# A change to a kernel

A Trainium2 kernel in raw Bass for eight cores. Each change is traced through the code before it is run; then its result is given, and at the end why.

## The inputs

From the reference program:

~~~python
D_MODEL = 1024
BATCH = 1
SEQ = 1024
DEPTH = 1
CHUNK = 64
PLE_DIM = 256
RET_HEADS = 4
RET_QK_DIM = 64
RET_V_DIM = 128
RET_ROT_BASE = 10000.0
ATT_Q_HEADS = 8
ATT_KV_HEADS = 2
ATT_HEAD_DIM = 64
WINDOW = 128
WINDOW_CHUNKS = WINDOW // CHUNK
ROPE_THETA = 500000.0
ROPE_DIM = ATT_HEAD_DIM // 4
D_FF = 2816
CONV_WIDTH = 3
LN_EPS = 1e-5
RMS_EPS = 1e-6
NEG_INF = -1e30
ALPHA = (2.0 * DEPTH) ** 0.25
BETA = (8.0 * DEPTH) ** -0.25
RET_Q_W = RET_HEADS * RET_QK_DIM
RET_V_W = RET_HEADS * RET_V_DIM
ATT_Q_W = ATT_Q_HEADS * ATT_HEAD_DIM
ATT_KV_W = ATT_KV_HEADS * ATT_HEAD_DIM
IN_WIDTHS = (RET_Q_W, RET_Q_W, RET_V_W, RET_V_W, ATT_Q_W, ATT_KV_W, ATT_KV_W)
IN_SCALES = (1.0, 1.0, BETA, 1.0, 1.0, 1.0, BETA)
IN_SPLITS = tuple(int(s) for s in np.cumsum(IN_WIDTHS)[:-1])
IN_COLS = sum(IN_WIDTHS)
MIX_WIDTH = RET_V_W + ATT_Q_W
kernel_name = "hybrid_retention_swa_sink_layer"
_drawn_inputs = setup_inputs
def setup_inputs(seed: int = 0) -> dict:
    key = jax.random.key(seed)
    ks = jax.random.split(key, 16)
    def nrm(k, shape, scale):
        return jax.random.normal(k, shape, jnp.float32) * scale
    x = nrm(ks[0], (BATCH, SEQ, D_MODEL), 1.0)
    p = nrm(ks[1], (DEPTH, BATCH, SEQ, PLE_DIM), 1.0)
    positions = (jax.random.randint(ks[2], (BATCH, 1), 0, 4096, jnp.int32)
                 + jnp.arange(SEQ, dtype=jnp.int32)[None, :])
    col_scale = jnp.concatenate([jnp.full((w,), s, jnp.float32) for w, s in zip(IN_WIDTHS, IN_SCALES)])
    w_in = nrm(ks[3], (DEPTH, D_MODEL, IN_COLS), D_MODEL ** -0.5) * col_scale
    w_out = nrm(ks[4], (DEPTH, MIX_WIDTH, D_MODEL), MIX_WIDTH ** -0.5 * BETA)
    attn_sinks = nrm(ks[5], (DEPTH, ATT_Q_HEADS), 0.5)
    ln1_g = 1.0 + nrm(ks[6], (DEPTH, D_MODEL), 0.02)
    ln1_b = nrm(ks[7], (DEPTH, D_MODEL), 0.02)
    w_up = nrm(ks[8], (DEPTH, D_MODEL, 2 * D_FF), D_MODEL ** -0.5)
    conv_w = nrm(ks[9], (DEPTH, CONV_WIDTH, 2 * D_FF), CONV_WIDTH ** -0.5)
    conv_b = nrm(ks[10], (DEPTH, 2 * D_FF), 0.02)
    w_down = nrm(ks[11], (DEPTH, D_FF, D_MODEL), D_FF ** -0.5 * BETA)
    ln2_g = 1.0 + nrm(ks[12], (DEPTH, D_MODEL), 0.02)
    ln2_b = nrm(ks[13], (DEPTH, D_MODEL), 0.02)
    w_ple_gate = nrm(ks[14], (DEPTH, D_MODEL, D_MODEL), D_MODEL ** -0.5)
    w_ple_proj = nrm(ks[15], (DEPTH, PLE_DIM, D_MODEL), PLE_DIM ** -0.5)
    return {"x": x, "p": p, "positions": positions, "w_in": w_in, "w_out": w_out,
            "attn_sinks": attn_sinks, "ln1_g": ln1_g, "ln1_b": ln1_b, "w_up": w_up,
            "conv_w": conv_w, "conv_b": conv_b, "w_down": w_down, "ln2_g": ln2_g,
            "ln2_b": ln2_b, "w_ple_gate": w_ple_gate, "w_ple_proj": w_ple_proj}
def setup_inputs(seed=0):
    import zlib
    import numpy as np
    out = dict(_drawn_inputs(seed))
    spreads = {}
    factors = {'attn_sinks': 8.0,
     'ln1_g': 2.9,
     'ln1_b': 3.079,
     'conv_b': 7.234,
     'ln2_g': 3.214,
     'ln2_b': 3.055}
    for name, (base, spread) in spreads.items():
        noise = np.random.default_rng([zlib.crc32(name.encode()), seed]).standard_normal(out[name].shape)
        drawn = base * np.exp(spread * noise) if base else spread * noise
        out[name] = __import__('jax').numpy.asarray(drawn.astype(out[name].dtype))
    for name, factor in factors.items():
        out[name] = (out[name] * factor).astype(out[name].dtype)
    return out
~~~

## The kernel

This version passes the check below. Parts that the changes do not touch are left out, as marked.

~~~python
import itertools
import numpy as np
import concourse.bass as bass
from concourse import mybir
from contextlib import ExitStack
P = 128
CORES = 8
TOKENS = 1024
MODEL = 1024
NK = MODEL // P
CHUNK = 64
RET_HEADS, RET_QK, RET_V = 4, 64, 128
PAIRS = RET_HEADS // 2
Q_HEADS, KV_HEADS, HEAD = 8, 2, 64
GROUP = Q_HEADS // KV_HEADS
FF = 2816
NF = FF // P
ROPE_DIM = HEAD // 4
HALF_R, HALF_A = RET_QK // 2, ROPE_DIM // 2
ALPHA = 2.0 ** 0.25
LN_EPS, RMS_EPS = 1e-5, 1e-6
HALO = 2
QW = P + HALO
WIN = 2 * P
Q0 = WIN - QW
PRE_T = TOKENS // P - 2
W = 512
MASKED = -1e30
WARM_UP = 8
ANGLE_MAGIC = 1.5 * 2.0 ** 23
TWO_PI = (6.28125, 1.9340515136718750e-3, 1.2551362e-6)
PI_BELOW = 3.1415925
EXCHANGE = [(d + HALF_A) % ROPE_DIM if d < ROPE_DIM else d for d in range(32)]
A_FREQ_R, A_FREQ_A, A_FREQ_PRE = 0, 1, 2
A_END = A_FREQ_PRE + HALF_R
B_QDEC = 0
B_KDEC = B_QDEC + PAIRS * QW
B_KDEC_PRE = B_KDEC + RET_HEADS
B_SDEC = B_KDEC_PRE + PRE_T * RET_HEADS
B_IDENT = B_SDEC + PAIRS
B_DECAY = B_IDENT + P
B_DECAY_H = B_DECAY + RET_HEADS * P
B_END = B_DECAY_H + RET_HEADS * HALO
C_PREV_MASK, C_HALO_KEEP = 0, 1
S_SINK, S_SINK_H, S_LN1 = 2, 6, 8
S_END = S_LN1 + 2 * NK
UNIT = 2048
SLOTS = 14
PREVIOUS = ["xT0", "xT1", "xT2", "x0", "x1", "x2"]
OTHERS = ["xw", "rk_hi", "x0_hi", "x1_hi", "x2_hi", "kx"]
GATES = 4
UNITS = ["rk", "xw", "rk_hi", "akv", "rq", "aq0", "aq1", "rg0", "rg1", "rv0", "rv1", "xT0", "xT1", "xT2", "x0", "x0_hi",
         "x1", "x1_hi", "x2", "x2_hi", "kx", "out3", "out0", "out1", "out2"]
LEAD = ["rk", "akv"]
LEAD_CUTS = (0, 1, 2, 4, 6, NK)
SLOT = {"akv": 0, "rq": 1, "aq0": 2, "aq1": 3, "rg0": 4, "rg1": 5, "xT0": 6, "xT1": 7, "rk": 8, "rv0": 9, "rv1": 10,
        "rk_hi": 11, "xw": 12, "xT2": 13, "x0": 0, "x1": 1, "x2": 2, "x0_hi": 3, "x1_hi": 4, "x2_hi": 5, "kx": 6, "out3": 7,
        "out0": 8, "out1": 11, "out2": 13}
TURNS = [4, 5, 1, 2, 0, 6, 9, 10, 8, 11]
GATE_HI = [12, 7, 13, 3]
_ffn = [f"up{f}" for f in range(NF)]
for _j in reversed(range(NF // 2)):
    _ffn.insert(2 * _j + 2, f"down{_j}")
GATE_PARTS = 4
GATE_FROM = 4
for _j in range(GATES):
    _ffn.insert(_ffn.index(f"up{GATE_FROM + 1 + _j * GATE_PARTS}") + 1, f"gate{_j}")
_ring = list(TURNS)
for _u in _ffn:
    SLOT[_u] = _ring.pop(0)
    if not _u.startswith("gate"):
        _ring.append(SLOT[_u])
UNITS += _ffn
SHARED = [u for u in UNITS if u not in PREVIOUS + OTHERS + LEAD] + ["ple"]
def build(nc, lead, xw, x_units, w_units, cst_a_in, cst_q_in, cst_b_in, small_in, pos_in, conv_in, ln2, pT_in, out):
    fp32, f32r = mybir.dt.float32, mybir.dt.float32r
    ALU, ACT, AX = mybir.AluOpType, mybir.ActivationFunctionType, mybir.AxisListType
    ctx = ExitStack()
    with ctx:
        offsets = {}
        place = {"next": nc.sbuf_base + (-nc.sbuf_base) % 64}
        def sb(name, shape, dt=fp32):
            t = nc.alloc_sbuf_tensor_at(name, [P] + list(shape), dt, offset=place["next"])
            offsets[t.name] = place["next"]
            size = 4 * int(np.prod(shape))
            place["next"] += size + (-size) % 32
            assert place["next"] <= nc.sbuf_top, name
            return t
        def over(name, first, shape, dt=fp32):
            return nc.alloc_sbuf_tensor_at(name, [P] + list(shape), dt, offset=offsets[first.name])
        def sem(name):
            return ctx.enter_context(nc.semaphore(name))
        slots = [sb(f"slot{j}", [UNIT]) for j in range(SLOTS)]
        parts = [over(f"part{j}", slots[j], [UNIT], f32r) for j in range(SLOTS)]
        rk_hi, rk_lo = parts[SLOT["rk_hi"]][:, :], parts[SLOT["rk"]][:, :]
        xT = slots[SLOT["xw"]][:, :].rearrange("p (k t) -> p k t", k=NK)
        cst_a, cst_b = sb("cst_a", [A_END]), sb("cst_b", [B_END])
        small = sb("small", [S_END])
        conv = sb("conv", [NF, 8])
        ones_rms, ones_ln, alpha_ident = sb("ones_rms", [P]), sb("ones_ln", [P]), sb("alpha_ident", [P])
        spare = sb("spare", [1])
        minus_half, eps_rms, eps_ln = sb("minus_half", [1]), sb("eps_rms", [1]), sb("eps_ln", [1])
        res, res_sq = sb("res", [NK, QW]), sb("res_sq", [NK, QW])
        mixT, hT = sb("mixT", [NK, QW]), sb("hT", [NK, QW])
        rstd1, bias_h, halo = sb("rstd1", [QW]), sb("bias_h", [NK]), sb("halo", [NK, HALO])
        newton = sb("newton", [QW])
        pT = sb("pT", [2, P])
        ple_w = over("ple_w", res, [UNIT])
        assert offsets[res.name] + 4 * UNIT <= offsets[mixT.name]
        x_hi = [over("x_hi0", res, [UNIT], f32r), over("x_hi1", mixT, [UNIT], f32r)]
        first_half = place["next"]
        xT2_hi = sb("xT2_hi", [UNIT], f32r)
        tall_hi = {"xT0": x_hi[0][:, :], "xT1": x_hi[1][:, :], "xT2": xT2_hi[:, :]}
        flat_hi = {f"x{j}": parts[SLOT[f"x{j}_hi"]][:, :] for j in range(3)}
        N_TRIG = 2 * WIN + PRE_T * HALF_R
        posi, pos = sb("posi", [WIN + PRE_T], mybir.dt.int32), sb("pos", [WIN + PRE_T])
# ... lines 117 to 127 left out
        k_pre = sb("k_pre", [PRE_T, RET_HEADS * RET_QK])
        k_hi = over("k_hi", rk_raw, [PRE_T, RET_HEADS * RET_QK], f32r)
        assert offsets[rk_raw.name] + 4 * PRE_T * RET_HEADS * RET_QK <= offsets[rkT.name]
        k_lo = over("k_lo", k_pre, [PRE_T, RET_HEADS * RET_QK], f32r)
        w_sums, w_sum, x_sum = over("w_sums", rq_rot, [4, NK]), over("w_sum", sin, [NK]), over("x_sum", by_sin, [QW])
        kx = slots[SLOT["kx"]][:, :].rearrange("p (k c) -> p k c", k=NK)
        hg = over("hg", k_pre, [NK, QW + 1])
        state_p, state_o = sb("state_p", [PAIRS, RET_V]), sb("state_o", [PAIRS, RET_V])
# ... lines 136 to 156 left out
        sig, o = sb("sig", [MODEL]), sb("o", [MODEL])
        assert max(place["next"], place["end"]) <= nc.sbuf_top
        gate_hi = [parts[j][:, :] for j in GATE_HI]
        ident = cst_b[:, B_IDENT:B_DECAY]
# ... lines 161 to 172 left out
        banks = [ctx.enter_context(nc.psum_tensor(f"bank{j}", [P, W], fp32)) for j in range(8)]
        def bank(j):
            return banks[j][:, :]
        U_BANK, D_BANK, T_BANK, GATE_BANK = ((6, 7), (0, 2)), (3, 1), (6, 7, 1, 2), (0, 3, 6)
        OUT_BANK, GROUPS = (0, 7, 6), (slice(0, 3), slice(3, 6), slice(6, NK))
        Z_TILES = (slice(0, 2), slice(2, 5), slice(5, NK))
        Z_LAST = Z_TILES[-1]
        PIECES = (slice(0, W), slice(W, 2 * W - P), slice(2 * W - P, 2 * W))
        def before(u):
            return next((v for v in reversed(UNITS[:UNITS.index(u)]) if SLOT[v] == SLOT[u]), None)
        landed = {u: sum(SLOT[v] == SLOT[u] and v not in OTHERS + LEAD for v in UNITS[:n + 1])
                  for n, u in enumerate(UNITS)}
        def unit(u, shape, buffer=slots):
            t = buffer[SLOT[u]][:, :]
            return t.rearrange("p (a b) -> p a b", a=shape[0]) if len(shape) == 2 else \
                t.rearrange("p (a b c) -> p a b c", a=shape[0], b=shape[1])
        unit_in = [sem(f"unit_in{j}") for j in range(SLOTS)]
        lead_in = {u: [sem(f"{u}_in{j}") for j in range(len(LEAD_CUTS) - 1)] for u in ("rk", "xw", "akv")}
        cst_a_s, cst_q_s, cst_b_s, pos_s, small_s, conv_s, pT_s, gains_s = (
            sem(n) for n in ("cst_a", "cst_q", "cst_b", "pos", "small", "conv", "pT", "gains"))
        out_s = sem("out")
        filled, alpha_s = sem("filled"), sem("alpha")
        angle_s, sine_s = sem("angle"), sem("sine")
        proj_rk, proj_ak, proj_rq, proj_aq, proj_v, proj_rg = (
            sem("proj_" + n) for n in ("rk", "ak", "rq", "aq", "v", "rg"))
        raw_rk, raw_ak, raw_rq, raw_aq = (sem("raw_" + n) for n in ("rk", "ak", "rq", "aq"))
        swap_rk, swap_rq = sem("swap_rk"), sem("swap_rq")
        rot_rk, rot_ak, rot_rq, rot_aq = (sem("rot_" + n) for n in ("rk", "ak", "rq", "aq"))
        v_s, v_even_s, silu_s = sem("v"), sem("v_even"), sem("silu")
        rk_hi_s, rk_lo_s, xT_lo_s, x_lo_s, x_hi_s = (
            sem(n) for n in ("rk_hi", "rk_lo", "xT_lo", "x_lo", "x_hi"))
        pre_proj, pre_read, pre_rot, k_hi_s, k_lo_s = (sem(n) for n in ("pre_proj", "pre_read", "pre_rot", "k_hi", "k_lo"))
        kprev_T, kprev_s = sem("kprev_T"), sem("kprev")
        r_score, r_decayed = sem("r_score"), sem("r_decayed")
        a_score, a_max, a_rest, a_exp, a_prob, a_pT, a_pT_s, a_y, a_mix = (
            sem("a_" + n) for n in ("score", "max", "rest", "exp", "prob", "pT", "pT_s", "y", "mix"))
        kx_done, kx_s, own_done, own_s, st_done, st_s = (
            sem(n) for n in ("kx_done", "kx", "own_done", "own", "st_done", "st"))
        r_y, r_sq, r_ms, r_rstd, r_mix = (sem("r_" + n) for n in ("y", "sq", "ms", "rstd", "mix"))
        o_done, r_added = sem("o_done"), sem("r_added")
        l_weights, l_mean, l_x, l_sq, l_var, l_rstd, l_z, l_h, l_halo = (
            sem("l_" + n) for n in ("weights", "mean", "x", "sq", "var", "rstd", "z", "h", "halo"))
        u_done, c_init, c_a, c_done, gelu_s, g_mul, g_hi_s, g_lo_s, down_hi_s, down_lo_s, d_done, d_half = (
            sem(n) for n in ("u_done", "c_init", "c_a", "c_done", "gelu", "g_mul", "g_hi", "g_lo", "down_hi", "down_lo",
                             "d_done", "d_half"))
        ple_s, l_hg, l_h_last, u0_s = (sem(n) for n in ("ple", "l_hg", "l_h_last", "u0"))
        ple_done, centred_d, centred_a = sem("ple_done"), sem("centred_d"), sem("centred_a")
        n_var, n_rstd, n_cg, n_h, n_T, n_hi, n_lo = (
            sem("n_" + n) for n in ("var", "rstd", "cg", "h", "T", "hi", "lo"))
        gate_hi_s, gate_lo_s = sem("gate_hi"), sem("gate_lo")
        gt_done, sig_s, gt_add = (sem(n) for n in ("gt_done", "sig", "gt_add"))
        dve_s, act_s = sem("dve"), sem("act")
        FILLS = 7
        GATE_TASKS = GATES * GATE_PARTS
        QUARTER = MODEL // 4
        def gate_part(q):
            return q // GATE_PARTS, slice(q % GATE_PARTS * (UNIT // GATE_PARTS),
                                          (q % GATE_PARTS + 1) * (UNIT // GATE_PARTS))
        def wait_unit(engine, u):
            engine.wait_ge(unit_in[SLOT[u]], 16 * landed[u])
        def lead_tile(u, j):
            a, b = LEAD_CUTS[j:j + 2]
            return slots[SLOT[u]][:, a * WIN:b * WIN]
        def lead_part(u, j):
            a, b = LEAD_CUTS[j:j + 2]
            flat, at = (xw, 0) if u == "xw" else (lead, LEAD.index(u) * P * UNIT)
            return flat[at + a * P * WIN:at + b * P * WIN].rearrange("(p c) -> p c", p=P)
        def last_use(u):
            kind = u.rstrip("0123456789")
            j = int(u[len(kind):] or 0)
            return {"rk": (pre_proj, PRE_T), "rk_hi": (pre_proj, PRE_T), "xw": (l_x, 1),
                    "akv": (proj_v, 1), "rq": (proj_rq, 1), "aq": (proj_aq, j + 1), "rg": (proj_rg, j + 1),
                    "rv": (st_done, 1), "kx": (st_done, 1),
                    "xT": (pre_proj, 2 * j + 2),
                    "x": (kx_done, NK), "x0_hi": (kx_done, NK), "x1_hi": (kx_done, NK), "x2_hi": (kx_done, NK),
                    "out": (o_done, (1, 2, 2, 3)[j % 4]),
                    "up": (u_done, 2 * j + 2), "down": (down_lo_s, 2 * j + 2)}[kind]
        block = ctx.enter_context(nc.Block())
        @block.sync
        def _(sp):
            def load(u):
                if before(u):
                    sp.wait_ge(*last_use(before(u)))
                src = x_units[PREVIOUS.index(u)] if u in PREVIOUS else w_units[SHARED.index(u)]
                sp.dma_start(slots[SLOT[u]][:, :], src).then_inc(unit_in[SLOT[u]], 16)
            for j in range(len(LEAD_CUTS) - 1):
                sp.dma_start(lead_tile("rk", j), lead_part("rk", j)).then_inc(lead_in["rk"][j], 16)
                if j % 2:
                    sp.dma_start(lead_tile("akv", j), lead_part("akv", j)).then_inc(lead_in["akv"][j], 16)
                if j == 2:
                    sp.dma_start(posi[:, :], pos_in).then_inc(pos_s, 16)
                    sp.dma_start(cst_a[:, :], cst_a_in).then_inc(cst_a_s, 16)
            load("rq")
            sp.dma_start(cst_b[:, 0:B_IDENT], cst_q_in).then_inc(cst_q_s, 16)
            for u in ("aq0", "aq1", "rg0", "rg1"):
                load(u)
            sp.dma_start(small[:, :], small_in).then_inc(small_s, 16)
            sp.dma_start(cst_b[:, B_IDENT:B_END], cst_b_in).then_inc(cst_b_s, 16)
            for u in UNITS[UNITS.index("rv0"):UNITS.index("kx")]:
                if u not in OTHERS:
                    load(u)
            sp.dma_start(pT[:, :, :], pT_in).then_inc(pT_s, 16)
            sp.dma_start(conv[:, :, :], conv_in).then_inc(conv_s, 16)
            for u in UNITS[UNITS.index("out3"):]:
                if u == f"up{NF // 2}":
                    sp.wait_ge(o_done, 3)
                    sp.dma_start(gains[:, :, :], ln2).then_inc(gains_s, 16)
                load(u)
            sp.wait_ge(l_var, 1)
            sp.wait_ge(l_h, Z_LAST.start)
            sp.wait_ge(l_h_last, 1)
            sp.dma_start(ple_w[:, :], w_units[SHARED.index("ple")]).then_inc(ple_s, 16)
            for n, cols in enumerate(PIECES):
                sp.wait_ge(gt_add, n + 1)
                sp.dma_start(out[:, cols], o[:, cols]).then_inc(out_s, 16)
            sp.wait_ge(out_s, 16 * len(PIECES))
        @block.tensor
        def _(pe):
            mm = nc.tensor.matmul
            def three(dst, a_hi, a_lo, b_hi, b_lo, first, last):
                mm(dst, a_hi, b_hi, start=first, stop=False)
                mm(dst, a_hi, b_lo, start=False, stop=False)
                return mm(dst, a_lo, b_hi, start=False, stop=last)
            def columns(dst, w, x):
                for k in range(NK):
                    last = mm(dst, w(k), x(k), start=k == 0, stop=k == NK - 1)
                return last
            def tokens(dst, x, w):
                for k in range(NK):
                    last = mm(dst, x(k), w(k), start=k == 0, stop=k == NK - 1)
                return last
            def window(k):
                return xT[:, k, :]
            def queries(k):
                return xT[:, k, Q0:WIN]
            pe.wait_ge(filled, 1)
            for _ in range(WARM_UP):
                mm(bank(6)[:, 0:P], ones_rms[:, :], ones_rms[:, :], start=True, stop=True)
            rk_w, akv_w = unit("rk", (NK, 256)), unit("akv", (NK, 256))
            RK_BANK = (0, 7)
            def lead_piece(u, k):
                if k in LEAD_CUTS:
                    pe.wait_ge(lead_in[u][LEAD_CUTS.index(k)], 16)
            for k in range(NK):
                lead_piece("rk", k)
                lead_piece("xw", k)
                for n in range(PAIRS):
                    last = mm(bank(RK_BANK[n])[:, 0:WIN], rk_w[:, k, n * P:(n + 1) * P], window(k), start=k == 0,
                              stop=k == NK - 1)
                    if k == NK - 1:
                        last.then_inc(proj_rk, 1)
                lead_piece("akv", k)
                last = mm(bank(1)[:, 0:WIN], akv_w[:, k, 0:P], window(k), start=k == 0, stop=k == NK - 1)
                if k == NK - 1:
                    last.then_inc(proj_ak, 1)
                for b in range(2):
                    last = mm(bank(2)[:, b * P:(b + 1) * P], xT[:, k, b * P:(b + 1) * P], akv_w[:, k, P:2 * P],
                              start=k == 0 and b == 0, stop=k == NK - 1 and b == 1, skip_group_check=True)
            last.then_inc(proj_v, 1)
            def project(u, dst, done):
                wait_unit(pe, u)
                w = unit(u, (NK, 256))
                for n in range(2):
                    last = columns(dst[:, n * QW:(n + 1) * QW], lambda k: w[:, k, n * P:(n + 1) * P], queries)
                last.then_inc(done, 1)
            project("rq", bank(4), proj_rq)
            project("aq0", bank(6), proj_aq)
            pe.wait_ge(raw_rk, 2)
            project("aq1", bank(7), proj_aq)
            project("rg0", bank(5), proj_rg)
            pe.wait_ge(raw_aq, 1)
            project("rg1", bank(6), proj_rg)
            pe.wait_ge(raw_rq, 1)
            def att_scores():
                pe.wait_ge(rot_aq, 2)
                pe.wait_ge(v_s, 1)
                for e in range(2):
                    dst = bank(1 + e).rearrange("p (c g k) -> p c g k", c=2, g=KV_HEADS)
                    runs = [(0, P, CHUNK), (CHUNK, CHUNK, CHUNK)] if e == 0 else [(0, P, P)]
                    for cp in range(2):
                        for at, key, size in runs:
                            last = mm(dst[:, cp, :, at:at + size],
                                      aqT[:, e, 2 * cp:2 * cp + 2, :].rearrange("p c i -> p (c i)"),
                                      akT[:, :, key:key + size], start=True, stop=True)
                    last.then_inc(a_score, 1)
                mm(bank(0)[0:GROUP * HALO, 0:2 * P].rearrange("p (g k) -> p g k", g=KV_HEADS),
                   aqT_h[:, :, :].rearrange("p c i -> p (c i)"), akT[:, :, 0:P], start=True, stop=True)\
                    .then_inc(a_score, 1)
            rv_w = [unit(f"rv{p}", (NK, 256)) for p in range(PAIRS)]
            for b in range(2):
                if b:
# ... lines 364 to 372 left out
            def transpose(dst, src, rows=P):
                return nc.tensor.transpose(dst, src, ident[0:rows, 0:rows])
# ... lines 375 to 385 left out
            PRE_BANK = (7, 0)
            for t in range(PRE_T):
                if t == 0:
                    pe.wait_ge(raw_aq, 2)
                    pe.wait_ge(rk_lo_s, 1)
                elif t == 1:
                    pe.wait_ge(a_exp, 3)
# ... lines 393 to 455 left out
            def retention_out(h):
                return bank(1 + h // 2)[:, (h % 2) * QW:(h % 2 + 1) * QW]
            def values_of(block, h):
                return rv[:, block, h * RET_V:(h + 1) * RET_V]
# ... lines 460 to 475 left out
            OUT_TILES = [range(g.start, g.stop) for g in GROUPS]
            def out_part(n, heads, first, last):
                for k in heads:
                    for m in OUT_TILES[n]:
                        w = unit(f"out{m // 2}", (NK, 256))
                        i = m - OUT_TILES[n][0]
                        ins = mm(bank(OUT_BANK[n])[:, i * QW:(i + 1) * QW], w[:, k, (m % 2) * P:(m % 2 + 1) * P],
                                 mixT[:, k, :], start=first and k == heads[0] and i == 0,
                                 stop=last and k == heads[-1] and m == OUT_TILES[n][-1], skip_group_check=True)
                return ins
# ... lines 486 to 544 left out
                def high(half):
                    cols = slice(half * W, (half + 1) * W)
                    mm(bank(D_BANK[half]), g_hi[:, f % 4, :], down_hi[:, f % 3, cols], start=f == 0, stop=False)
                    mm(bank(D_BANK[half]), g_hi[:, f % 4, :], down_lo[:, f % 3, cols], start=False, stop=False)
                    if f == 0:
                        pe.wait_ge(alpha_s, 1)
                        for k in range(4 * half, 4 * half + 4):
                            mm(bank(D_BANK[half])[:, (k % 4) * P:(k % 4 + 1) * P], hT[:, k, HALO:QW],
                               alpha_ident[:, :], start=False, stop=False)
                def low(half):
                    cols = slice(half * W, (half + 1) * W)
                    if half == 0:
                        pe.wait_ge(g_lo_s, f + 1)
                    return mm(bank(D_BANK[half]), g_lo[:, f % 4, :], down_hi[:, f % 3, cols], start=False,
                              stop=f == NF - 1)
# ... lines 560 to 573 left out
            def embed(parts):
                for q, k in parts:
                    dst = bank(4 + q // 2)[:, q % 2 * QUARTER:(q % 2 + 1) * QUARTER]
                    last = mm(dst, pT[:, k, :], ple_rows[:, k, q * QUARTER:(q + 1) * QUARTER], start=k == 0, stop=k == 1)
                return last
            EMBED = [(q, k) for q in range(4) for k in range(2)]
# ... lines 580 to 587 left out
            def turn(q):
                pe.wait_ge(n_h, q + 1)
                for i in range(2):
                    last = transpose(bank(T_BANK[q])[:, i * P:(i + 1) * P],
                                     h2[:, q * QUARTER + i * P:q * QUARTER + (i + 1) * P])
                last.then_inc(n_T, 1)
            def gate_columns(k, piece):
                return slice((k % 2) * MODEL + piece.start, (k % 2) * MODEL + piece.stop)
            def gate_high_rows(n, k):
                dst = bank(GATE_BANK[n])[:, 0:PIECES[n].stop - PIECES[n].start]
                cols = gate_columns(k, PIECES[n])
                if n == 0 and k % 2 == 0:
                    pe.wait_ge(n_hi, k // 2 + 1)
                mm(dst, h2T_hi[:, k, :], gate_hi[k // 2][:, cols], start=k == 0, stop=False)
                mm(dst, h2T_hi[:, k, :], parts[SLOT[f"gate{k // 2}"]][:, cols], start=False, stop=False)
            def gate_low_rows(n, k):
                dst = bank(GATE_BANK[n])[:, 0:PIECES[n].stop - PIECES[n].start]
                if n == 0 and k % 4 == 0:
                    pe.wait_ge(n_lo, k // 4 + 1)
                return mm(dst, h2T_lo[:, k, :], gate_hi[k // 2][:, gate_columns(k, PIECES[n])], start=False,
                          stop=k == NK - 1)
# ... lines 609 to 622 left out
            last.then_inc(gt_done, 1)
            for n in range(1, len(PIECES)):
                for k in range(NK):
                    gate_high_rows(n, k)
# ... lines 627 to 629 left out
        @block.scalar
        def _(act):
            A = nc.scalar.activation
            steps = {"n": 0}
            def copy(dst, src):
                return A(dst, src, ACT.Copy)
            def split_hi(dst, u):
                act.wait_ge(unit_in[SLOT[u]], 16 * landed[u])
                return copy(dst, slots[SLOT[u]][:, :])
            for j in range(len(LEAD_CUTS) - 1):
                act.dma_start(lead_tile("xw", j), lead_part("xw", j)).then_inc(lead_in["xw"][j], 16)
                if j % 2 == 0:
                    act.dma_start(lead_tile("akv", j), lead_part("akv", j)).then_inc(lead_in["akv"][j], 16)
            act.wait_ge(filled, 1)
            copy(newton[:, 0:P], ones_rms[:, :])
            def swap(dst, src, done):
                for at in (0, RET_QK):
                    for a, b in ((at, at + HALF_R), (at + HALF_R, at)):
                        act.dma_start(dst[a:a + HALF_R, :], src[b:b + HALF_R, :]).then_inc(done, 16)
            for j in range(len(LEAD_CUTS) - 1):
                act.wait_ge(lead_in["rk"][j], 16)
            copy(rk_hi, slots[SLOT["rk"]][:, :]).then_inc(rk_hi_s, 1)
            for n in range(PAIRS):
                act.wait_ge(proj_rk, n + 1)
                copy(rk_raw[:, n, :], bank((0, 7)[n])[:, 0:WIN]).then_inc(raw_rk, 1)
            act.wait_ge(proj_ak, 1)
            copy(ak_raw[:, :], bank(1)[:, 0:WIN]).then_inc(raw_ak, 1)
            act.wait_ge(proj_v, 1)
            copy(av[:, :, :].rearrange("p b e -> p (b e)"), bank(2)[:, 0:256]).then_inc(v_s, 1)
            act.wait_ge(raw_rk, 2)
            swap(rk_sw, rk_raw[:, :, :].rearrange("p n t -> p (n t)"), swap_rk)
# ... lines 661 to 663 left out
            act.wait_ge(proj_rq, 1)
            copy(rq_raw[:, :, :].rearrange("p n t -> p (n t)"), bank(4)[:, 0:2 * QW]).then_inc(raw_rq, 1)
            for j in range(2):
                act.wait_ge(proj_aq, j + 1)
                copy(aq_raw[:, 2 * j:2 * j + 2, :].rearrange("p n t -> p (n t)"), bank(6 + j)[:, 0:2 * QW])\
                    .then_inc(raw_aq, 1)
                if j == 0:
# ... lines 671 to 673 left out
            def tall_split(j):
                split_hi(tall_hi[f"xT{j}"], f"xT{j}").then_inc(x_hi_s, 1)
            tall_split(0)
            def flat_split(j):
                act.wait_ge(*last_use(before(f"x{j}_hi")))
                split_hi(flat_hi[f"x{j}"], f"x{j}").then_inc(x_hi_s, 1)
            def exps(n, src, dst, rows, blocks):
                act.wait_ge(a_max, n + 1)
                act.wait_ge(a_rest, n // 2 + 1)
                for b in range(blocks):
                    A(dst[0:rows, b, :], src[0:rows, b * P:(b + 1) * P], ACT.Exp, bias=stat[0:rows, n, 1, b:b + 1],
                      scale=HEAD ** -0.5, accum_out=stat[0:rows, n, 2, b:b + 1])
                A(stat[0:rows, n, 4, 0:blocks], stat[0:rows, n, 3, 0:blocks], ACT.Exp).then_inc(a_exp, 1)
# ... lines 687 to 691 left out
            act.wait_ge(proj_v, 2)
            copy(rv[:, 0, :], bank(3)).then_inc(v_s, 1)
            for j in range(2):
                flat_split(j)
            act.wait_ge(proj_v, 3)
            copy(rv[:, 1, :], bank(4)).then_inc(v_s, 1)
            flat_split(2)
            for j in range(2):
# ... lines 700 to 702 left out
            for e in range(2):
                act.wait_ge(a_pT, e + 1)
                copy(probsT[:, e, :, :].rearrange("p b q -> p (b q)"), bank(1 + e)).then_inc(a_pT_s, 1)
            act.wait_ge(a_pT, 3)
            copy(probsT_h[:, :, :].rearrange("p g q -> p (g q)"), bank(3)[:, 0:16]).then_inc(a_pT_s, 1)
            for t in range(PRE_T):
                act.wait_ge(pre_rot, t + 1)
                copy(k_hi[:, t, :], k_pre[:, t, :]).then_inc(k_hi_s, 1)
            act.wait_ge(a_y, 1)
            for e in range(2):
                copy(mixT[:, 4:8, HALO + e * CHUNK:HALO + (e + 1) * CHUNK],
                     bank(4)[:, e * 256:(e + 1) * 256].rearrange("p (c i) -> p c i", c=GROUP))
            copy(mixT[:, 4:8, 0:HALO], bank(5)[:, 0:8].rearrange("p (c i) -> p c i", c=GROUP)).then_inc(a_mix, 1)
            def take_kx(k):
                act.wait_ge(kx_done, k + 1)
                copy(kx[:, k, :], bank((7, 0)[k % 2])[:, 0:256]).then_inc(kx_s, 1)
            for k in range(NK):
                take_kx(k)
# ... lines 721 to 737 left out
            def rsqrt(y, v, eps):
                A(y, v, ACT.Ln, bias=eps).then_inc(act_s, 1)
                steps["n"] += 1
                act.wait_ge(act_s, steps["n"])
                return A(y, y, ACT.Exp, scale=-0.5)
# ... lines 743 to 752 left out
            for m in range(Z_LAST.start):
                act.wait_ge(l_z, 1 if m < Z_TILES[0].stop else 2)
                A(hT[:, m, HALO:QW], res[:, m, HALO:QW], ACT.Identity, bias=ln1_b[:, m:m + 1]).then_inc(l_h, 1)
            act.wait_ge(conv_s, 16)
            def down_split(f):
                if f % 2 == 0:
                    wait_unit(act, f"down{f // 2}")
                if f >= 3:
                    act.wait_ge(d_done, f - 2)
                copy(down_hi[:, f % 3, :], unit(f"down{f // 2}", (2, MODEL))[:, f % 2, :]).then_inc(down_hi_s, 1)
            def conv_first(f, part):
                if f == 0:
                    act.wait_ge(u0_s, part + 1)
                act.wait_ge(u_done, 2 * f + part + 1)
                if f >= 2 and part == 0:
                    act.wait_ge(g_mul, f - 1)
                par = conv[:, f, part * 4:part * 4 + 4]
                u = bank(U_BANK[f % 2][part]) if f else u0[:, part, :]
                A(conv_ab[:, f % 2, part, :], u[:, HALO:QW], ACT.Identity,
                  scale=par[:, 2:3], bias=par[:, 3:4]).then_inc(c_init, 1)
            def gate_high(q):
                j, cols = gate_part(q)
                wait_unit(act, f"gate{j}")
                copy(gate_hi[j][:, cols], slots[SLOT[f"gate{j}"]][:, cols]).then_inc(gate_hi_s, 1)
            down_split(0)
            for f in range(NF):
# ... lines 779 to 794 left out
        def _(dve):
            V = nc.vector
            steps = {"n": 0}
            def own(ins):
                ins.then_inc(dve_s, 1)
                steps["n"] += 1
            def settle():
                dve.wait_ge(dve_s, steps["n"])
            def split_lo(dst, src, hi):
                return V.tensor_tensor(dst, src, hi.bitcast(fp32), ALU.subtract)
            def unit_lo(u, hi):
                return split_lo(parts[SLOT[u]][:, :], slots[SLOT[u]][:, :], hi)
            dve.wait_ge(pos_s, 16)
            dve.wait_ge(cst_a_s, 16)
# ... lines 809 to 828 left out
            for part in TWO_PI:
                for turns in (turns_hi, turns_lo):
                    own(V.scalar_tensor_tensor(out=ang, in0=turns, scalar=-part, in1=ang, op0=ALU.mult, op1=ALU.add))
                    settle()
            own(V.tensor_scalar(ang, ang, PI_BELOW, -PI_BELOW, ALU.min, ALU.max))
            settle()
            V.tensor_copy(cos[:, :], ang).then_inc(angle_s, 1)
            dve.wait_ge(rk_hi_s, 1)
            dve.wait_ge(proj_rk, 2)
            split_lo(rk_lo, slots[SLOT["rk"]][:, :], rk_hi).then_inc(rk_lo_s, 1)
            dve.wait_ge(sine_s, 2)
            own(V.tensor_tensor(cos[:, :], cos[:, :], cos[:, :], ALU.mult))
            settle()
            own(V.tensor_scalar(cos[:, :], cos[:, :], -2.0, 1.0, ALU.mult, ALU.add))
            settle()
            def rotate(raw, swapped, trig, toks, n, products_read=None):
                if products_read is not None:
                    dve.wait_ge(*products_read)
                width = toks.stop - toks.start
# ... lines 848 to 864 left out
            def tables(view, c):
                shape = [P, PRE_T, RET_HEADS, HALF_R]
                return V.tensor_tensor(view, c.unsqueeze(2).to_broadcast(shape),
                                       k_decay_pre.unsqueeze(3).to_broadcast(shape), ALU.mult)
            for j in range(2):
                dve.wait_ge(raw_aq, j + 1)
                a, b = rotate(aq_raw[:, 2 * j:2 * j + 2, :], None, trig_a, slice(Q0, WIN), 2,
                              (rot_aq, 1) if j else (rot_ak, 1))
                V.tensor_tensor(aqT_h[:, 2 * j:2 * j + 2, :], a[:, :, 0:HALO], b[:, :, 0:HALO], ALU.add)
                for e in range(2):
# ... lines 875 to 892 left out
            def tall_lo(j):
                dve.wait_ge(x_hi_s, j + 1)
                unit_lo(f"xT{j}", tall_hi[f"xT{j}"]).then_inc(xT_lo_s, 1)
            def flat_lo(j):
                dve.wait_ge(x_hi_s, PRE_T // 2 + j + 1)
                unit_lo(f"x{j}", flat_hi[f"x{j}"]).then_inc(x_lo_s, 1)
            def row_max(n, scores, rows, blocks):
                own(V.reduce_max(stat[0:rows, n, 0, 0:blocks], scores[0:rows, :].rearrange("p (b k) -> p b k", k=P),
                                 AX.X))
            def both(j):
                return stat[:, 0:2, j, :], stat[0:GROUP * HALO, 2, j, 0:KV_HEADS]
            def att_max():
                sinks = sink.unsqueeze(1).to_broadcast([P, 2, 4]), sink_h
                for top, snk in zip(both(0), sinks):
                    own(V.scalar_tensor_tensor(out=top, in0=top, scalar=HEAD ** -0.5, in1=snk, op0=ALU.mult,
                                               op1=ALU.max))
                settle()
                for neg, top, count in zip(both(1), both(0), (2, 1)):
                    V.tensor_scalar(neg, top, -1.0, None, ALU.mult).then_inc(a_max, count)
                for rest, snk, top in zip(both(3), sinks, both(0)):
                    V.tensor_tensor(rest, snk, top, ALU.subtract).then_inc(a_rest, 1)
            def att_normalise(n, dst, rows, blocks):
                dve.wait_ge(a_exp, n + 1)
                total = stat[0:rows, n, 5, 0:blocks]
                own(V.tensor_tensor(total, stat[0:rows, n, 2, 0:blocks], stat[0:rows, n, 4, 0:blocks], ALU.add))
                settle()
                own(V.reciprocal(total, total))
                settle()
                V.tensor_tensor(dst, dst, total.unsqueeze(2).to_broadcast([rows, blocks, P]), ALU.mult)\
                    .then_inc(a_prob, 1)
# ... lines 923 to 942 left out
            def pre_lo(t):
                dve.wait_ge(k_hi_s, t + 1)
                split_lo(k_lo[:, t, :], k_pre[:, t, :], k_hi[:, t, :]).then_inc(k_lo_s, 1)
            for t in range(PRE_T):
                dve.wait_ge(pre_proj, t + 1)
# ... lines 948 to 976 left out
            def row_sums(j):
                wait_unit(dve, f"out{j}")
                own(V.reduce_sum(w_sums[:, j, :], unit(f"out{j}", (NK, 256)), AX.X))
# ... lines 980 to 1001 left out
            def refine(y, v, eps, tmp):
                own(V.scalar_tensor_tensor(out=tmp, in0=y, scalar=-0.5, in1=y, op0=ALU.mult, op1=ALU.mult))
                settle()
                own(V.scalar_tensor_tensor(out=tmp, in0=v, scalar=eps, in1=tmp, op0=ALU.add, op1=ALU.mult))
                settle()
                own(V.scalar_tensor_tensor(out=y, in0=tmp, scalar=1.5, in1=y, op0=ALU.add, op1=ALU.mult))
                settle()
# ... lines 1009 to 1025 left out
            def with_gain(n):
                tiles = GROUPS[n]
                shape = [P, tiles.stop - tiles.start, QW]
                dve.wait_ge(r_added, n + 1)
                V.tensor_tensor(hg[:, tiles, 0:QW], res[:, tiles, :], ln1_g[:, tiles].unsqueeze(2).to_broadcast(shape),
                                ALU.mult).then_inc(l_hg, 1)
# ... lines 1032 to 1043 left out
            def by_tile(x):
                return x.unsqueeze(2).to_broadcast([P, NK, HALO])
# ... lines 1046 to 1048 left out
            for n, tiles in enumerate(Z_TILES):
# ... lines 1050 to 1056 left out
                if n == 1:
                    settle()
                    V.tensor_tensor(hT[:, :, 0:HALO], halo[:, :, :], by_tile(bias_h[:, :]), ALU.add)\
                        .then_inc(l_halo, 1)
            dve.wait_ge(l_z, len(Z_TILES))
            V.tensor_tensor(hT[:, Z_LAST, HALO:QW], res[:, Z_LAST, HALO:QW],
                            ln1_b[:, Z_LAST].unsqueeze(2).to_broadcast([P, NK - Z_LAST.start, P]), ALU.add)\
# ... lines 1064 to 1077 left out
            def down_rest(f):
                dve.wait_ge(down_hi_s, f + 1)
                split_lo(down_lo[:, f % 3, :], unit(f"down{f // 2}", (2, MODEL))[:, f % 2, :], down_hi[:, f % 3, :])\
                    .then_inc(down_lo_s, 1)
            def conv_taps(f, part):
                dve.wait_ge(c_init, 2 * f + part + 1)
                par = conv[:, f, part * 4:part * 4 + 4]
                c = conv_ab[:, f % 2, part, :]
                for back in (1, 2):
                    u = (bank(U_BANK[f % 2][part]) if f else u0[:, part, :])[:, HALO - back:QW - back]
                    last = V.scalar_tensor_tensor(out=c, in0=u, scalar=par[:, 2 - back:3 - back], in1=c, op0=ALU.mult,
                                                  op1=ALU.add)
                    if back == 1:
                        own(last)
                        settle()
                last.then_inc((c_a, c_done)[part], 1)
            def gated(f):
# ... lines 1095 to 1104 left out
                dve.wait_ge(g_mul, f + 1)
                split_lo(g_lo[:, f % 4, :], g_ff[:, f % 2, :], g_hi[:, f % 4, :]).then_inc(g_lo_s, 1)
            def gate_low(q):
                j, cols = gate_part(q)
                dve.wait_ge(gate_hi_s, q + 1)
                split_lo(parts[SLOT[f"gate{j}"]][:, cols], slots[SLOT[f"gate{j}"]][:, cols], gate_hi[j][:, cols])\
                    .then_inc(gate_lo_s, 1)
# ... lines 1112 to 1155 left out
        def _(pool):
            G = nc.gpsimd
# ... lines 1158 to 1165 left out
            pool.wait_ge(alpha_s, 1)
            def split_lo(dst, src, hi):
                return G.tensor_tensor(dst, src, hi.bitcast(fp32), ALU.subtract)
            def unit_lo(u, hi):
                return split_lo(parts[SLOT[u]][:, :], slots[SLOT[u]][:, :], hi)
# ... lines 1171 to 1176 left out
def constants():
# ... lines 1178 to 1190 left out
    in_query = np.concatenate([np.arange(P - HALO, P), np.arange(P)])
    to_state = PRE_T * P - 1.0 - np.arange(PRE_T * P).reshape(PRE_T, P).T
    for h, g in enumerate(gamma):
        decay = np.where(same, g ** np.abs(i - j), np.where(later, g ** np.maximum(i - j, 0), 0.0))
# ... lines 1195 to 1203 left out
def kernel(x, p, positions, w_in, w_out, attn_sinks, ln1_g, ln1_b, w_up, conv_w, conv_b,
# ... lines 1205 to 1211 left out
    pos = np.asarray(positions)[0]
    def by_partition(w):
        return w.reshape(-1, P, w.shape[1]).transpose(1, 0, 2).reshape(P, -1)
    heads = np.arange(Q_HEADS * HEAD).reshape(KV_HEADS, GROUP, HEAD).transpose(1, 0, 2).reshape(-1)
    aq = w_in[:, 1536 + heads]
    w_out = w_out[np.concatenate([np.arange(512), 512 + heads]), :]
    units = {"rq": w_in[:, 0:256], "rk": w_in[:, 256:512], "akv": w_in[:, 2048:2304]}
    for j in range(2):
        cols = slice(j * 256, (j + 1) * 256)
        units[f"rv{j}"], units[f"rg{j}"] = w_in[:, 512:1024][:, cols], w_in[:, 1024:1536][:, cols]
        units[f"aq{j}"] = aq[:, cols]
    for j in range(4):
        units[f"out{j}"] = w_out[:, j * 256:(j + 1) * 256]
        units[f"gate{j}"] = w_gate[j * 256:(j + 1) * 256]
    units["ple"] = w_ple
    units = {u: by_partition(w) for u, w in units.items()}
    def cut(w):
        return np.concatenate([w[:, i * WIN:j * WIN].reshape(-1) for i, j in itertools.pairwise(LEAD_CUTS)])
    lead = a(np.concatenate([cut(units[u]) for u in LEAD]))
    for f in range(NF):
        units[f"up{f}"] = np.concatenate([by_partition(w_up[:, half * FF + f * P:half * FF + (f + 1) * P])
                                          for half in range(2)], 1)
    for j in range(NF // 2):
        units[f"down{j}"] = by_partition(w_down[j * 256:(j + 1) * 256])
    w_units = a(np.stack([units[u] for u in SHARED]))
    cst_a, cst_b = constants()
    sinks = np.asarray(attn_sinks)[0]
    own = np.repeat(sinks.reshape(KV_HEADS, 2, 2).transpose(2, 1, 0).reshape(2, 4), CHUNK, axis=0)
    halo = np.zeros((P, KV_HEADS), np.float32)
    halo[:GROUP * HALO] = np.repeat(sinks.reshape(KV_HEADS, GROUP).T, HALO, axis=0)
    norms = [np.asarray(t)[0].reshape(NK, P).T for t in (ln1_g, ln1_b)]
    conv = a(np.concatenate([conv_w, conv_b[None]], 0).reshape(4, 2, NF, P).transpose(3, 2, 1, 0).reshape(P, NF, 8))
    ln2 = a(np.tile(np.stack([np.asarray(t)[0] for t in (ln2_g, ln2_b)]), (P, 1, 1)))
    front = (PRE_T + 1) * P
    x_all = np.concatenate([np.zeros((front, MODEL), x.dtype), x])
    pos_all = np.concatenate([np.zeros(front, pos.dtype), pos])
    in_maps = []
    for c in range(CORES):
        t0 = c * P
        before, window = x_all[t0:t0 + PRE_T * P], x_all[t0 + PRE_T * P:t0 + front + P]
        x_units = [by_partition(before[j * 256:(j + 1) * 256].T) for j in range(PRE_T // 2)] + \
                  [by_partition(before[j * 256:(j + 1) * 256]) for j in range(PRE_T // 2)]
        core = np.zeros((P, 2), np.float32)
        core[:, C_PREV_MASK], core[:, C_HALO_KEEP] = (MASKED, 0.0) if c == 0 else (0.0, 1.0)
        in_maps.append({
            "lead": lead, "xw": cut(by_partition(window.T)), "x_units": a(np.stack(x_units)), "w_units": w_units,
            "cst_a_in": cst_a, "cst_q_in": a(cst_b[:, 0:B_IDENT]), "cst_b_in": a(cst_b[:, B_IDENT:B_END]),
            "small_in": a(np.concatenate([core, own, halo] + norms, 1)),
            "pos_in": a(np.concatenate([np.tile(pos_all[t0 + PRE_T * P:t0 + front + P], (P, 1)),
                                        pos_all[t0:t0 + PRE_T * P].reshape(PRE_T, P).T], 1)),
            "conv_in": conv, "ln2": ln2,
            "pT_in": a(by_partition(p[t0:t0 + P].T).reshape(P, 2, P)),
        })
    nc = bass.Bass("TRN2", target_bir_lowering=False)
    args = {n: nc.dram_tensor(n, t.shape, mybir.dt.from_np(t.dtype), kind="ExternalInput").ap()
            for n, t in in_maps[0].items()}
    args["out"] = nc.dram_tensor("out", (P, MODEL), mybir.dt.float32, kind="ExternalOutput").ap()
    build(nc, **args)
    r = run_bass_kernel_spmd(nc, in_maps, core_ids=list(range(CORES)))
    return np.concatenate([r.results[c]["out"] for c in range(CORES)]).reshape(1, TOKENS, MODEL)
~~~

## The check

Each version is built for the chip and then run in the instruction-level simulator with its race detector on. The run must end, and the outputs must be finite and agree with the reference within bounds. A version can fail by a data race, a semaphore race, a deadlock, NaN or inf, wrong values, a read of memory that it has not written, or a refusal by the build. The simulator fills memory that was never written with NaN and refuses most reads of bytes that still belong to an earlier tile.

## Change 1, to the kernel above

~~~diff
--- before.py
+++ after.py
@@ -51,9 +51,9 @@
 GATES = 4
 UNITS = ["rk", "xw", "rk_hi", "akv", "rq", "aq0", "aq1", "rg0", "rg1", "rv0", "rv1", "xT0", "xT1", "xT2", "x0", "x0_hi",
          "x1", "x1_hi", "x2", "x2_hi", "kx", "out3", "out0", "out1", "out2"]
-LEAD = ["rk", "akv"]
+LEAD = ["akv", "rk", "xw"]
 LEAD_CUTS = (0, 1, 2, 4, 6, NK)
-SLOT = {"akv": 0, "rq": 1, "aq0": 2, "aq1": 3, "rg0": 4, "rg1": 5, "xT0": 6, "xT1": 7, "rk": 8, "rv0": 9, "rv1": 10,
+SLOT = {"akv": 4, "rq": 1, "aq0": 2, "aq1": 3, "rg0": 0, "rg1": 5, "xT0": 6, "xT1": 7, "rk": 8, "rv0": 9, "rv1": 10,
         "rk_hi": 11, "xw": 12, "xT2": 13, "x0": 0, "x1": 1, "x2": 2, "x0_hi": 3, "x1_hi": 4, "x2_hi": 5, "kx": 6, "out3": 7,
         "out0": 8, "out1": 11, "out2": 13}
 TURNS = [4, 5, 1, 2, 0, 6, 9, 10, 8, 11]
@@ -72,7 +72,7 @@
         _ring.append(SLOT[_u])
 UNITS += _ffn
 SHARED = [u for u in UNITS if u not in PREVIOUS + OTHERS + LEAD] + ["ple"]
-def build(nc, lead, xw, x_units, w_units, cst_a_in, cst_q_in, cst_b_in, small_in, pos_in, conv_in, ln2, pT_in, out):
+def build(nc, lead, x_units, w_units, cst_a_in, cst_q_in, cst_b_in, small_in, pos_in, conv_in, ln2, pT_in, out):
     fp32, f32r = mybir.dt.float32, mybir.dt.float32r
     ALU, ACT, AX = mybir.AluOpType, mybir.ActivationFunctionType, mybir.AxisListType
     ctx = ExitStack()
@@ -93,7 +93,11 @@
         slots = [sb(f"slot{j}", [UNIT]) for j in range(SLOTS)]
         parts = [over(f"part{j}", slots[j], [UNIT], f32r) for j in range(SLOTS)]
         rk_hi, rk_lo = parts[SLOT["rk_hi"]][:, :], parts[SLOT["rk"]][:, :]
-        xT = slots[SLOT["xw"]][:, :].rearrange("p (k t) -> p k t", k=NK)
+        FIRST, STEP = SLOT[LEAD[0]], SLOT[LEAD[1]] - SLOT[LEAD[0]]
+        assert [SLOT[u] for u in LEAD] == [FIRST + i * STEP for i in range(3)]
+        lead_tiles = over("lead_tiles", slots[FIRST], [3, STEP, UNIT])
+        akv_in, rk_in, x_in = (lead_tiles[:, i, 0, :] for i in range(3))
+        xT = x_in.rearrange("p (k t) -> p k t", k=NK)
         cst_a, cst_b = sb("cst_a", [A_END]), sb("cst_b", [B_END])
         small = sb("small", [S_END])
         conv = sb("conv", [NF, 8])
@@ -187,7 +191,7 @@
             return t.rearrange("p (a b) -> p a b", a=shape[0]) if len(shape) == 2 else \
                 t.rearrange("p (a b c) -> p a b c", a=shape[0], b=shape[1])
         unit_in = [sem(f"unit_in{j}") for j in range(SLOTS)]
-        lead_in = {u: [sem(f"{u}_in{j}") for j in range(len(LEAD_CUTS) - 1)] for u in ("rk", "xw", "akv")}
+        lead_in = [sem(f"lead_in{j}") for j in range(len(LEAD_CUTS) - 1)]
         cst_a_s, cst_q_s, cst_b_s, pos_s, small_s, conv_s, pT_s, gains_s = (
             sem(n) for n in ("cst_a", "cst_q", "cst_b", "pos", "small", "conv", "pT", "gains"))
         out_s = sem("out")
@@ -230,13 +234,10 @@
                                           (q % GATE_PARTS + 1) * (UNIT // GATE_PARTS))
         def wait_unit(engine, u):
             engine.wait_ge(unit_in[SLOT[u]], 16 * landed[u])
-        def lead_tile(u, j):
-            a, b = LEAD_CUTS[j:j + 2]
-            return slots[SLOT[u]][:, a * WIN:b * WIN]
-        def lead_part(u, j):
-            a, b = LEAD_CUTS[j:j + 2]
-            flat, at = (xw, 0) if u == "xw" else (lead, LEAD.index(u) * P * UNIT)
-            return flat[at + a * P * WIN:at + b * P * WIN].rearrange("(p c) -> p c", p=P)
+        def lead_piece(j):
+            a, b = (WIN * k for k in LEAD_CUTS[j:j + 2])
+            return (lead_tiles[:, :, 0, a:b],
+                    lead[3 * P * a:3 * P * b].rearrange("(p u c) -> p u c", p=P, u=3))
         def last_use(u):
             kind = u.rstrip("0123456789")
             j = int(u[len(kind):] or 0)
@@ -255,10 +256,8 @@
                     sp.wait_ge(*last_use(before(u)))
                 src = x_units[PREVIOUS.index(u)] if u in PREVIOUS else w_units[SHARED.index(u)]
                 sp.dma_start(slots[SLOT[u]][:, :], src).then_inc(unit_in[SLOT[u]], 16)
-            for j in range(len(LEAD_CUTS) - 1):
-                sp.dma_start(lead_tile("rk", j), lead_part("rk", j)).then_inc(lead_in["rk"][j], 16)
-                if j % 2:
-                    sp.dma_start(lead_tile("akv", j), lead_part("akv", j)).then_inc(lead_in["akv"][j], 16)
+            for j in range(0, len(LEAD_CUTS) - 1, 2):
+                sp.dma_start(*lead_piece(j)).then_inc(lead_in[j], 16)
                 if j == 2:
                     sp.dma_start(posi[:, :], pos_in).then_inc(pos_s, 16)
                     sp.dma_start(cst_a[:, :], cst_a_in).then_inc(cst_a_s, 16)
@@ -308,20 +307,16 @@
             pe.wait_ge(filled, 1)
             for _ in range(WARM_UP):
                 mm(bank(6)[:, 0:P], ones_rms[:, :], ones_rms[:, :], start=True, stop=True)
-            rk_w, akv_w = unit("rk", (NK, 256)), unit("akv", (NK, 256))
+            rk_w, akv_w = (x.rearrange("p (k m) -> p k m", k=NK) for x in (rk_in, akv_in))
             RK_BANK = (0, 7)
-            def lead_piece(u, k):
+            for k in range(NK):
                 if k in LEAD_CUTS:
-                    pe.wait_ge(lead_in[u][LEAD_CUTS.index(k)], 16)
-            for k in range(NK):
-                lead_piece("rk", k)
-                lead_piece("xw", k)
+                    pe.wait_ge(lead_in[LEAD_CUTS.index(k)], 16)
                 for n in range(PAIRS):
                     last = mm(bank(RK_BANK[n])[:, 0:WIN], rk_w[:, k, n * P:(n + 1) * P], window(k), start=k == 0,
                               stop=k == NK - 1)
                     if k == NK - 1:
                         last.then_inc(proj_rk, 1)
-                lead_piece("akv", k)
                 last = mm(bank(1)[:, 0:WIN], akv_w[:, k, 0:P], window(k), start=k == 0, stop=k == NK - 1)
                 if k == NK - 1:
                     last.then_inc(proj_ak, 1)
@@ -636,10 +631,8 @@
             def split_hi(dst, u):
                 act.wait_ge(unit_in[SLOT[u]], 16 * landed[u])
                 return copy(dst, slots[SLOT[u]][:, :])
-            for j in range(len(LEAD_CUTS) - 1):
-                act.dma_start(lead_tile("xw", j), lead_part("xw", j)).then_inc(lead_in["xw"][j], 16)
-                if j % 2 == 0:
-                    act.dma_start(lead_tile("akv", j), lead_part("akv", j)).then_inc(lead_in["akv"][j], 16)
+            for j in range(1, len(LEAD_CUTS) - 1, 2):
+                act.dma_start(*lead_piece(j)).then_inc(lead_in[j], 16)
             act.wait_ge(filled, 1)
             copy(newton[:, 0:P], ones_rms[:, :])
             def swap(dst, src, done):
@@ -647,8 +640,8 @@
                     for a, b in ((at, at + HALF_R), (at + HALF_R, at)):
                         act.dma_start(dst[a:a + HALF_R, :], src[b:b + HALF_R, :]).then_inc(done, 16)
             for j in range(len(LEAD_CUTS) - 1):
-                act.wait_ge(lead_in["rk"][j], 16)
-            copy(rk_hi, slots[SLOT["rk"]][:, :]).then_inc(rk_hi_s, 1)
+                act.wait_ge(lead_in[j], 16)
+            copy(rk_hi, rk_in).then_inc(rk_hi_s, 1)
             for n in range(PAIRS):
                 act.wait_ge(proj_rk, n + 1)
                 copy(rk_raw[:, n, :], bank((0, 7)[n])[:, 0:WIN]).then_inc(raw_rk, 1)
@@ -835,7 +828,7 @@
             V.tensor_copy(cos[:, :], ang).then_inc(angle_s, 1)
             dve.wait_ge(rk_hi_s, 1)
             dve.wait_ge(proj_rk, 2)
-            split_lo(rk_lo, slots[SLOT["rk"]][:, :], rk_hi).then_inc(rk_lo_s, 1)
+            split_lo(rk_lo, rk_in, rk_hi).then_inc(rk_lo_s, 1)
             dve.wait_ge(sine_s, 2)
             own(V.tensor_tensor(cos[:, :], cos[:, :], cos[:, :], ALU.mult))
             settle()
@@ -1225,9 +1218,9 @@
         units[f"gate{j}"] = w_gate[j * 256:(j + 1) * 256]
     units["ple"] = w_ple
     units = {u: by_partition(w) for u, w in units.items()}
-    def cut(w):
-        return np.concatenate([w[:, i * WIN:j * WIN].reshape(-1) for i, j in itertools.pairwise(LEAD_CUTS)])
-    lead = a(np.concatenate([cut(units[u]) for u in LEAD]))
+    def cut(*three):
+        return np.concatenate([np.stack([w[:, i * WIN:j * WIN] for w in three], 1).reshape(-1)
+                               for i, j in itertools.pairwise(LEAD_CUTS)])
     for f in range(NF):
         units[f"up{f}"] = np.concatenate([by_partition(w_up[:, half * FF + f * P:half * FF + (f + 1) * P])
                                           for half in range(2)], 1)
@@ -1254,7 +1247,7 @@
         core = np.zeros((P, 2), np.float32)
         core[:, C_PREV_MASK], core[:, C_HALO_KEEP] = (MASKED, 0.0) if c == 0 else (0.0, 1.0)
         in_maps.append({
-            "lead": lead, "xw": cut(by_partition(window.T)), "x_units": a(np.stack(x_units)), "w_units": w_units,
+            "lead": a(cut(units["akv"], units["rk"], by_partition(window.T))), "x_units": a(np.stack(x_units)), "w_units": w_units,
             "cst_a_in": cst_a, "cst_q_in": a(cst_b[:, 0:B_IDENT]), "cst_b_in": a(cst_b[:, B_IDENT:B_END]),
             "small_in": a(np.concatenate([core, own, halo] + norms, 1)),
             "pos_in": a(np.concatenate([np.tile(pos_all[t0 + PRE_T * P:t0 + front + P], (P, 1)),
~~~

### Trace

1. The hunks in order.
 - `LEAD` becomes akv, rk, xw. `SLOT` moves akv from 0 to 4 and rg0 from 4 to 0.
 - `build` loses the `xw` argument.
 - A tensor `lead_tiles` of [P, 3, STEP, UNIT] is laid over slot 4 onward, with views `akv_in`, `rk_in`, `x_in`, and `xT` on `x_in`.
 - `lead_in` becomes five semaphores instead of fifteen.
 - `lead_piece(j)` moves three units in one DMA.
 - The SP loop issues pieces 0, 2, 4 and the ACT loop pieces 1, 3.
 - PE takes `rk_w` and `akv_w` from the views and waits once per cut.
 - ACT waits on all five before `copy(rk_hi, rk_in)`; DVE reads `rk_in`.
 - The host `cut` stacks three arrays, and `lead` is now per core.

2. Does the overlay land on the right slots? `FIRST` = 4 and `STEP` = 8 − 4 = 4, so the assert compares [4, 8, 12] with [4, 8, 12] and holds. Each slot is 4·2048 = 8192 bytes, a multiple of 32, so slots are contiguous. One `STEP` of `lead_tiles` is 4·8192 = 32768 bytes, so index i at column 0 starts at slots 4, 8 and 12.

3. The tensor is 3·32768 = 98304 bytes and begins 32768 bytes past the slot base, ending 131072 bytes past it. Slots end at 14·8192 = 114688, so its last 16384 bytes lie over `cst_a` and what follows. Are those bytes ever accessed through it? All uses fix the third index to 0, so the highest byte reached is the end of slot 12. `place["next"]` is not moved by `over`, so no space is added. 131072 bytes is also well below the roughly 208 KiB per partition that the Trainium skill's SBUF page leaves usable.

4. DMA shapes. `LEAD_CUTS` = (0, 1, 2, 4, 6, 8), WIN = 256. For j = 0, a, b = 0, 256: destination [128, 3, 256], source `lead[0:98304]` viewed as [128, 3, 256]. For j = 2, a, b = 512, 1024: both sides [128, 3, 512], source from 384·512 = 196608. For j = 4, a, b = 1536, 2048: source 589824 to 786432, the end of 3·128·2048. The destination's middle dimension steps 8192 elements inside a row of 24576. The skill's DMA page warns against non-leading SBUF dimensions that step whole partitions; this step stays inside the partition.

5. Does the host order match? `np.stack([...], 1).reshape(-1)` gives partition, unit, column for each cut, and cuts are concatenated. Piece j starts at 384·256·LEAD_CUTS[j] elements, equal to `3 * P * a`. Units come as akv, rk, window, matching `akv_in, rk_in, x_in`. Sizes are [128, 2048] each: akv is 256 columns times 8 row blocks, and the window is 256 tokens times 8. The `in_maps` keys match the new `build` signature in the printed places: `lead` replaces both.

6. Are all five pieces issued and awaited? `range(0, 5, 2)` gives 0, 2, 4 on SP, and `range(1, 5, 2)` gives 1, 3 on ACT. The `if j == 2` branch still runs, so `posi` and `cst_a` are loaded. Each semaphore gets 16 from exactly one DMA, so the full increment means that piece has landed, as the DMA page states. No two of the five pieces share a semaphore.

7. PE loop. At k = 0, 1, 2, 4, 6 it waits on `lead_in` 0, 1, 2, 3, 4. At k = 3 the data is in piece 2 (tiles 2 and 3), already awaited; at k = 7 it is in piece 4. Every wait covers rk, xw and akv together, so the dropped separate waits lose nothing. `rk_w[:, k, ...]`, `window(k)` and `akv_w[:, k, ...]` read columns 256k to 256k+256 of their slots.

8. ACT and DVE. ACT waits on all five, then writes slot 11 from `rk_in`. DVE writes `rk_lo` in place over slot 8 after `rk_hi_s` and `proj_rk` 2, so the ACT read and the PE reads are done. `rk_in` is the same address as the old `slots[SLOT["rk"]]`, in fp32.

9. The slot exchange: is slot 0 safe? `before("rg0")` scans for slot 0 and finds none, so it loads at once; no earlier writer uses slot 0. `before("x0")` is now rg0, so `load("x0")` waits `(proj_rg, 1)`, attached to the last matmul of rg0. The skill's TensorE page states that matmuls complete in program order, so all reads of slot 0 are over.

10. Could that later wait block SP? Ahead of x0 SP has issued rq, aq0, aq1, rg0, rg1, rv0, rv1 and xT0 to xT2. PE reaches rg0 after rq, aq0, `raw_rk` 2 and aq1. `raw_rk` comes from ACT after the lead waits and `proj_rk`. None depends on x0, so no cycle closes.

11. Slot 4: is x1_hi still guarded? `before("x1_hi")` is akv, so `flat_split(1)` waits `(proj_v, 1)`. That increment is on the last lead matmul, the b = 1 product at k = 7, after every printed read of akv. The ACT write therefore follows. up0 then takes slot 4 after x1_hi with `(kx_done, NK)`, as the chain in `last_use` gives.

12. Counts of `unit_in`. Slot 0: rg0 is 1, x0 is 2, and the first up unit there is 3, so the waits are 16, 32, 48. PE's wait at 16 precedes `proj_rg` 1, which gates the x0 DMA; so 32 cannot satisfy it early. The up unit there waits `kx_done` NK, after ACT's wait for x0. Slot 4: akv is in `LEAD` and x1_hi in `OTHERS`, so up0 is 1 and its wait is 16. `landed` follows from the same lists, so the two agree.

13. `SHARED` and unit indices: xw was already left out through `OTHERS`, and rk and akv remain in `LEAD`. The order in `w_units` does not alter, and host and device use the same list.

14. Do the strided lead DMAs collide with others in flight? They touch only slots 4, 8 and 12. SP's unguarded loads go to slots 1, 2, 3, 0, 5, 9, 10, 6, 7 and 13. Byte sets are disjoint, and the five pieces have disjoint columns. Left-out lines such as those of `kernel` and the readers of `xT` for `l_x` may name the old semaphores; no printed line shows that.

15. Weighing: every changed address, count and wait closes. The riskiest new access is the x0 load over rg0's slot, closed by `sp.wait_ge(*last_use(before(u)))` with `(proj_rg, 1)`. Next is the strided write through `lead_tiles`, closed by the slot assert and the matching host order. The forecast is a pass, with small doubt left for unseen lines.

Verdict before the run: it passes the check (chance of passing: 88 in 100).

### Result

The version passed the check. It also gave the right result on a Trainium2 chip.

## Why change 1 passed

A near version read memory that it had not written, or went out of bounds:

~~~text
RuntimeError: Attempt to read data for sbuf tensor slot8_51 (id: 14) accessed memory that's potentially conflicting with
  - lead_tiles_156 (line 90, 
~~~

From that version to this one:

~~~diff
--- before.py
+++ after.py
@@ -94,5 +94,9 @@
         parts = [over(f"part{j}", slots[j], [UNIT], f32r) for j in range(SLOTS)]
         rk_hi, rk_lo = parts[SLOT["rk_hi"]][:, :], parts[SLOT["rk"]][:, :]
-        xT = slots[SLOT["xw"]][:, :].rearrange("p (k t) -> p k t", k=NK)
+        FIRST, STEP = SLOT[LEAD[0]], SLOT[LEAD[1]] - SLOT[LEAD[0]]
+        assert [SLOT[u] for u in LEAD] == [FIRST + i * STEP for i in range(3)]
+        lead_tiles = over("lead_tiles", slots[FIRST], [3, STEP, UNIT])
+        akv_in, rk_in, x_in = (lead_tiles[:, i, 0, :] for i in range(3))
+        xT = x_in.rearrange("p (k t) -> p k t", k=NK)
         cst_a, cst_b = sb("cst_a", [A_END]), sb("cst_b", [B_END])
         small = sb("small", [S_END])
@@ -231,7 +235,4 @@
         def wait_unit(engine, u):
             engine.wait_ge(unit_in[SLOT[u]], 16 * landed[u])
-        FIRST, STEP = SLOT[LEAD[0]], SLOT[LEAD[1]] - SLOT[LEAD[0]]
-        assert [SLOT[u] for u in LEAD] == [FIRST + i * STEP for i in range(3)]
-        lead_tiles = over("lead_tiles", slots[FIRST], [3, STEP, UNIT])
         def lead_piece(j):
             a, b = (WIN * k for k in LEAD_CUTS[j:j + 2])
@@ -307,5 +308,5 @@
             for _ in range(WARM_UP):
                 mm(bank(6)[:, 0:P], ones_rms[:, :], ones_rms[:, :], start=True, stop=True)
-            rk_w, akv_w = unit("rk", (NK, 256)), unit("akv", (NK, 256))
+            rk_w, akv_w = (x.rearrange("p (k m) -> p k m", k=NK) for x in (rk_in, akv_in))
             RK_BANK = (0, 7)
             for k in range(NK):
@@ -641,5 +642,5 @@
             for j in range(len(LEAD_CUTS) - 1):
                 act.wait_ge(lead_in[j], 16)
-            copy(rk_hi, slots[SLOT["rk"]][:, :]).then_inc(rk_hi_s, 1)
+            copy(rk_hi, rk_in).then_inc(rk_hi_s, 1)
             for n in range(PAIRS):
                 act.wait_ge(proj_rk, n + 1)
@@ -828,5 +829,5 @@
             dve.wait_ge(rk_hi_s, 1)
             dve.wait_ge(proj_rk, 2)
-            split_lo(rk_lo, slots[SLOT["rk"]][:, :], rk_hi).then_inc(rk_lo_s, 1)
+            split_lo(rk_lo, rk_in, rk_hi).then_inc(rk_lo_s, 1)
             dve.wait_ge(sine_s, 2)
             own(V.tensor_tensor(cos[:, :], cos[:, :], cos[:, :], ALU.mult))
~~~

The delicate place is naming. Each lead DMA writes through `lead_tiles`, a tensor laid over `slots[FIRST]` with `over(...)`, so the slot tensors at 4, 8 and 12 share bytes with it but are different tensors to the simulator. The passing version reads those bytes through views of the writer: `akv_in, rk_in, x_in = (lead_tiles[:, i, 0, :] ...)`, used by `rk_w, akv_w`, by `xT`, by `copy(rk_hi, rk_in)` and by `split_lo(rk_lo, rk_in, rk_hi)`.

The near version wrote under `lead_tiles` but kept `unit("rk", (NK, 256))` and `slots[SLOT["rk"]][:, :]`. Its message is a read of `slot8` conflicting with `lead_tiles`; `SLOT["rk"]` is 8, so the read is one of rk. The message prints no instruction; likely it is PE's first lead matmul, which read `unit("rk", ...)`. Its `xT` through slot 12 and `akv_w` through slot 4 had the same form; not run past the first refusal.

The rule comes from the check's statement, that most reads of bytes still belonging to an earlier tile are refused, and from the message. The addresses are equal either way, so the refusal concerns names, not misplaced data. The other slots under the overlay stay clear because the DMAs write only `[:, :, 0, a:b]`.

The trace in hindsight. The forecast was right. The layout and ordering risks were closed by steps 2, 4, 5, 9 and 11. The risk shown by the near version was not: step 8 rests on `rk_in` being at "the same address as the old" slot, which holds equally for the refused version, and no step matched the writer's tensor to the reader's. Step 15 ranked the x0 load riskiest instead. The result settles the doubt in step 14 about left-out lines naming old semaphores.

To carry over. When a DMA is moved to an overlapping tensor laid over existing slots, check that the reads of the bytes, before they are rewritten, go through a view of the tensor that wrote them; for most reads equal addresses do not satisfy this simulator.
